# A change to a kernel

A Trainium2 kernel in raw Bass. Each change is traced through the code before it is run; then its result is given, and at the end why.

## The inputs

From the reference program:

~~~python
D_MODEL = 1024
BATCH = 1
SEQ = 1024
DEPTH = 1
CHUNK = 64
PLE_DIM = 256
EPS = 1e-6
LRU_WIDTH = D_MODEL // 2
LRU_BLOCKS = 8
LRU_BLOCK = LRU_WIDTH // LRU_BLOCKS
CONV_WIDTH = 4
LRU_C = 8.0
N_Q_HEADS = 8
N_KV_HEADS = 2
HEAD_DIM = 64
Q_GROUP = N_Q_HEADS // N_KV_HEADS
WINDOW = 128
WINDOW_CHUNKS = WINDOW // CHUNK
ATTN_WIDTH = N_Q_HEADS * HEAD_DIM
KV_WIDTH = N_KV_HEADS * HEAD_DIM
MIX_WIDTH = LRU_WIDTH + ATTN_WIDTH
IN_WIDTH = 2 * LRU_WIDTH + ATTN_WIDTH + 2 * KV_WIDTH
D_FF = 4 * D_MODEL
NEG_INF = -1e30
kernel_name = "hymba_rglru_swa_sink_alibi_block"
_drawn_inputs = setup_inputs
def setup_inputs(seed: int = 0) -> dict:
    key = jax.random.key(seed)
    ks = jax.random.split(key, 24)
    f32 = jnp.float32
    def nrm(k, shape, scale):
        return jax.random.normal(k, shape, f32) * scale
    def gain(k, shape):
        return 1.0 + 0.05 * jax.random.normal(k, shape, f32)
    a0 = jax.random.uniform(ks[10], (DEPTH, LRU_WIDTH), f32, 0.9, 0.999)
    base = a0 ** (1.0 / LRU_C)
    lam = jnp.log(base) - jnp.log1p(-base)
    return {
        "x": nrm(ks[0], (BATCH, SEQ, D_MODEL), 1.0),
        "p": nrm(ks[1], (DEPTH, BATCH, SEQ, PLE_DIM), 1.0),
        "g_mix": gain(ks[2], (DEPTH, D_MODEL)),
        "w_in": nrm(ks[3], (DEPTH, D_MODEL, IN_WIDTH), D_MODEL ** -0.5),
        "w_conv": nrm(ks[4], (DEPTH, CONV_WIDTH, LRU_WIDTH), CONV_WIDTH ** -0.5),
        "b_conv": nrm(ks[5], (DEPTH, LRU_WIDTH), 0.02),
        "w_lru_a": nrm(ks[6], (DEPTH, LRU_BLOCKS, LRU_BLOCK, LRU_BLOCK), LRU_BLOCK ** -0.5),
        "b_lru_a": nrm(ks[7], (DEPTH, LRU_WIDTH), 0.02),
        "w_lru_i": nrm(ks[8], (DEPTH, LRU_BLOCKS, LRU_BLOCK, LRU_BLOCK), LRU_BLOCK ** -0.5),
        "b_lru_i": nrm(ks[9], (DEPTH, LRU_WIDTH), 0.02),
        "lru_lambda": lam,
        "sinks": nrm(ks[11], (DEPTH, N_Q_HEADS), 0.5),
        "g_lru_out": gain(ks[12], (DEPTH, LRU_WIDTH)),
        "g_attn_out": gain(ks[13], (DEPTH, ATTN_WIDTH)),
        "w_out": nrm(ks[14], (DEPTH, MIX_WIDTH, D_MODEL), MIX_WIDTH ** -0.5),
        "g_ffn": gain(ks[15], (DEPTH, D_MODEL)),
        "w_ff1": nrm(ks[16], (DEPTH, D_MODEL, D_FF), D_MODEL ** -0.5),
        "w_ff2": nrm(ks[17], (DEPTH, D_FF, D_MODEL), D_FF ** -0.5),
        "g_ple": gain(ks[18], (DEPTH, D_MODEL)),
        "w_ple_gate": nrm(ks[19], (DEPTH, D_MODEL, D_MODEL), D_MODEL ** -0.5),
        "w_ple_proj": nrm(ks[20], (DEPTH, PLE_DIM, D_MODEL), PLE_DIM ** -0.5),
        "g_final": gain(ks[21], (D_MODEL,)),
    }
def setup_inputs(seed=0):
    import zlib
    import numpy as np
    out = dict(_drawn_inputs(seed))
    spreads = {}
    factors = {'b_lru_a': 21.369, 'b_lru_i': 8.0, 'g_ple': 25.929}
    for name, (base, spread) in spreads.items():
        noise = np.random.default_rng([zlib.crc32(name.encode()), seed]).standard_normal(out[name].shape)
        drawn = base * np.exp(spread * noise) if base else spread * noise
        out[name] = __import__('jax').numpy.asarray(drawn.astype(out[name].dtype))
    for name, factor in factors.items():
        out[name] = (out[name] * factor).astype(out[name].dtype)
    return out
~~~

## The kernel

This version passes the check below. Parts that the changes do not touch are left out, as marked.

~~~python
from contextlib import ExitStack
import numpy as np
import concourse.bass as bass
from concourse import mybir
F32 = mybir.dt.float32
F32R = mybir.dt.float32r
ALU = mybir.AluOpType
ACT = mybir.ActivationFunctionType
AX = mybir.AxisListType
P = 128
SEQ = 1024
D = 1024
KD = D // P
HALF = SEQ // 2
# ... lines 15 to 37 left out
PARTS = ((0, HALF), (HALF, HALF // 2), (HALF + HALF // 2, HALF // 2))
LAST = len(PARTS) - 1
# ... lines 40 to 52 left out
H_MIX, H_LRU, H_ATT, H_PLE = 0, 16, 24, 32
# ... lines 54 to 57 left out
GATE_TOKENS = (PARTS[0], (HALF, HALF), PARTS[1], PARTS[2])
# ... lines 59 to 63 left out
POOL_OUT, DVE_OUT = (6, 7), range(6)
LAST_HALVES = PARTS[LAST][1] // P
# ... lines 66 to 76 left out
def build(nc, x, p, vectors, gates_w, w_in, w_out, w_ff1, w_ff2, w_ple_gate, w_ple_proj, alibi, out):
    ctx = ExitStack()
    with ctx:
# ... lines 80 to 85 left out
        XT, HH, HL, WH, WL, ST = 0, 32 * KB, 64 * KB, 96 * KB, 112 * KB, 128 * KB
        T, Y, G, Q = 144 * KB, 160 * KB, 176 * KB, 192 * KB
        KV = 208 * KB
        xT = at("xT", XT, [P, KD, SEQ])
        h_hi = at("h_hi", HH, [P, KD, SEQ], F32R)
# ... lines 91 to 122 left out
        t_hi = {1: at("t1_hi", G + 8 * KB, [P, LT, HALF], F32R), 2: at("t2_hi", T, [P, LT, HALF], F32R),
                3: h_hi[:, 0:LT, 0:HALF], 4: at("t4_hi", Q + 8 * KB, [P, LT, HALF], F32R)}
# ... lines 125 to 136 left out
        r_fin = at("r_fin", KV, [P, SEQ])
# ... lines 138 to 145 left out
        for name, shape in (("r_mix", [P, SEQ]), ("ident", [P, P]), ("ones", [P, P]), ("vec", [P, NVEC]),
# ... lines 147 to 153 left out
        r_mix, ident, ones, vec = (small[n] for n in ("r_mix", "ident", "ones", "vec"))
# ... lines 155 to 158 left out
        (v_mix, v_conv, v_bconv, v_ba, v_bi, v_lam, v_lru, v_att, v_ffn, v_ple, v_fin, sink) = (
            vec[:, VEC[n]] for n in VEC)
        c_tanh, c_exp = lam[:, 4, :], lam[:, 5, :]
        bank = [ctx.enter_context(nc.psum_tensor(f"bank{i}", [P, HALF], F32)) for i in range(8)]
        x_in = [sem(f"x_in{i}") for i in range(8)]
        stage_in = [sem(f"stage_in{i}") for i in range(STAGES)]
        vec_in, gatew_in, bias_in, p_in = sem("vec_in"), sem("gatew_in"), sem("bias_in"), sem("p_in")
        pw_in, pw_high, pw_ready, pp_kept = sem("pw_in"), sem("pw_high"), sem("pw_ready"), sem("pp_kept")
        last_square = sem("last_square")
        first_w_in, first_x_in, third_x_in, last_done = (
            sem(n) for n in ("first_w_in", "first_x_in", "third_x_in", "last_done"))
        first_high, first_low = sem("first_high"), sem("first_low")
        out_ready = [sem(f"out_ready{k}") for k in range(KD)]
# ... lines 172 to 178 left out
        w_high, h_high, sq_done, rms_done, lam_exp, gates_sig, lru_tanh, lru_exp, lru_root = (
            sem(n) for n in ("w_high", "h_high", "sq_done", "rms_done", "lam_exp", "gates_sig", "lru_tanh",
# ... lines 181 to 199 left out
        fin_diagonal, fin_spread, fin_kept = (sem(n) for n in ("fin_diagonal", "fin_spread", "fin_kept"))
# ... lines 201 to 203 left out
        def half(hf):
            return slice(hf * HALF, (hf + 1) * HALF)
# ... lines 206 to 258 left out
        def gate_block(i, n):
            m = n ^ i
            return slice(m * HD, (m + 1) * HD)
        def place(s):
            return (s % 2, s // 2) if s < 4 else (s // 2, s % 2)
        def piece_free(eng, n):
            if n < 2:
                eng.wait_ge(main_done, 6 + 2 * n)
            elif n < IN_PIECES:
                eng.wait_ge(main_done, 4 * (n + 1))
            elif n < IN_PIECES + 2:
                eng.wait_ge(main_done, L0 + 8 * (n - IN_PIECES + 1))
            else:
                eng.wait_ge(main_done, A0 + 12 + 4 * (n - IN_PIECES - 2))
        def tokens(part):
            return slice(PARTS[part][0], sum(PARTS[part]))
        def span(n):
            return (half(n % 2), HALF) if n < SS_FIN else (tokens(n - SS_FIN), PARTS[n - SS_FIN][1])
        def ring_tile(ring, q):
            return ring[:, q % RING, :] if q < SQ_BY[SS_FIN] else ring[:, q % RING, 0:PARTS[LAST][1]]
        def result(k, part):
            return xT[:, k, tokens(part)]
        def cell(q):
            m, t = CELLS[q]
# ... lines 283 to 292 stand in the diff
            first = tokens(LAST).start + c * P
            return r_fin[:, first:first + P]
        def cell_square(q):
            return sq2[:, (SQ_BY[SS_FIN - 1] + q) % RING, 0:cell(q)[3]]
        def add_square(eng, n, i, ring, total):
            q = SQ_BY[n] - SQ_TILES[n] + i
            if n >= 2 and i == 0:
                eng.wait_ge(ss_done, n - 1)
            eng.wait_ge(sq_done, q + 1)
            if q >= 1:
                eng.wait_ge(sq_used, q)
            dst, src = total[:, span(n)[0]], ring_tile(ring, q)
            if i == 0:
                eng.tensor_copy(dst, src).then_inc(sq_used, 1)
            else:
                eng.tensor_tensor(dst, dst, src, ALU.add).then_inc(sq_used, 1)
        block = ctx.enter_context(nc.Block())
        @block.sync
        def _(sp):
            def load_x(i):
                hf, k = i // 4, 2 * (i % 4)
                sp.dma_start(xT[:, k:k + 2, half(hf)], x.rearrange("(k p) t -> p k t", p=P)[:, k:k + 2, half(hf)]
                             ).then_inc(x_in[i], 16)
            def load_half(s, src):
                if s >= STAGES:
                    sp.wait_ge(w_split, s - STAGES + 1)
                sp.dma_start(stage[:, s % STAGES, :], src).then_inc(stage_in[s % STAGES], 16)
            def load_piece(n, w, i):
# ... lines 321 to 327 stand in the diff
                    x_in[1] if k == 2 else third_x_in, 16)
            for s in range(1, 4):
                if s > 1:
                    load_x(s)
                load_half(s, w_in[place(s)])
            for i in range(4, 8):
                load_x(i)
            for n in range(2, IN_PIECES):
                load_piece(n, w_in, n)
                if n == 2:
                    sp.dma_start(gate_w[:, :, :, :], gates_w).then_inc(gatew_in, 16)
            load_piece(IN_PIECES, w_out, 0)
            sp.wait_ge(y_normed, LT)
            sp.dma_start(bias[:, :], alibi).then_inc(bias_in, 16)
            for i in range(1, OUT_PIECES):
                load_piece(IN_PIECES + i, w_out, i)
            load_piece(FF_FIRST, w_ff1, 0)
            load_piece(FF_FIRST + 1, w_ff2, 0)
            def load_w1(b):
                for h in range(2):
                    sp.dma_start(w_raw[:, FF_FIRST % 2, h * HP:(h + 1) * HP], w_ff1[b, h]).then_inc(w1_in, 16)
            def load_w2(b):
                sp.wait_ge(ff2_done, 16 * b)
                for h in range(2):
                    sp.dma_start(w_raw[:, (FF_FIRST + 1) % 2, h * HP:(h + 1) * HP], w_ff2[b, h]).then_inc(w2_in, 16)
            sp.wait_ge(ff1_done, 4)
            load_w1(1)
            load_w2(1)
            with sp.Fori(2, FF_BLOCKS) as b:
                sp.wait_ge(prod_done, PRODUCTS * b - PRODUCTS)
                load_w1(b)
                load_w2(b)
            sp.wait_ge(prod_done, PRODUCTS * (FF_BLOCKS - 2) + 3)
            sp.dma_start(pT[:, :, :], p.rearrange("(k q) t -> q k t", q=P)).then_inc(p_in, 16)
            for h in range(2):
                sp.dma_start(pw_raw[:, h * HP:(h + 1) * HP], w_ple_proj[0, h]).then_inc(pw_in, 16)
            sp.wait_ge(prod_done, PRODUCTS * (FF_BLOCKS - 2) + 5)
            for i in range(GATE_PIECES):
                load_half(2 * (GATE_FIRST + i), w_ple_gate[i, 0])
                if i == 0:
                    sp.wait_ge(u_scaled, 4 * (FF_BLOCKS - 1))
                load_half(2 * (GATE_FIRST + i) + 1, w_ple_gate[i, 1])
            out_tiles = out.rearrange("(k p) t -> p k t", p=P)
            for part in range(LAST):
                for pair in range(KD // 2):
                    k = 2 * pair
                    sp.wait_ge(out_ready[k], part + 1)
                    sp.wait_ge(out_ready[k + 1], part + 1)
                    sp.dma_start(out_tiles[:, k:k + 2, tokens(part)], result(slice(k, k + 2), part)
                                 ).then_inc(out_done[pair], 16)
            for run in SP_STORES:
                for k in range(run.start, run.stop):
                    sp.wait_ge(out_ready[k], LAST + 1)
                sp.dma_start(out_tiles[:, run, tokens(LAST)], result(run, LAST)).then_inc(last_done, 16)
            for pair in range(KD // 2):
                sp.wait_ge(out_done[pair], 16 * LAST)
            sp.wait_ge(last_done, 16 * (len(SP_STORES) + len(ACT_STORES)))
        @block.gpsimd
        def _(pool):
            pool.memset(ident[:, :], 0.0).then_inc(pool_chain, 1)
            pool.memset(ones[:, :], 1.0).then_inc(consts, 1)
# ... lines 389 to 401 left out
            def probs(u):
                pool.wait_ge(den_done, u + 1)
                e = prob[:, u % 2, :].rearrange("p (b k) -> p b k", k=P)
                pool.tensor_tensor(e, e, den[:, u % 2, :].unsqueeze(2).to_broadcast([P, 8, P]),
                                   ALU.mult).then_inc(p_ready, 1)
# ... lines 407 to 461 left out
                w2_low(b)
                w1_low(b + 1)
            w2_low(FF_BLOCKS - 1)
            sums(SS_PLE, sq2, acc2)
            low(2 * GATE_FIRST)
            low(2 * GATE_FIRST + 1)
            total_rest(pool, SS_PLE)
            low(2 * (GATE_FIRST + 1))
            low(2 * (GATE_FIRST + 1) + 1)
            sums(SS_PLE + 1, sq2, acc2)
            total_rest(pool, SS_PLE + 1)
            def final_add(q):
                m, t, tok, _ = cell(q)
                if m == 0:
                    pool.wait_ge(ss_done, SS_PLE + t + 1)
                pool.wait_ge(sq_done, SQ_BY[SS_FIN - 1] + q + 1)
                pool.wait_ge(sq_used, SQ_BY[SS_FIN - 1] + q)
                dst = acc2[:, tok]
                if m == 0:
                    pool.tensor_copy(dst, cell_square(q)).then_inc(sq_used, 1)
                else:
                    pool.tensor_tensor(dst, dst, cell_square(q), ALU.add).then_inc(sq_used, 1)
            for q in range(len(CELLS) - 2):
                final_add(q)
            pool.wait_ge(x_scaled, KD)
            pool.wait_ge(fin_kept, 1)
            for k in POOL_OUT:
                pool.tensor_tensor(result(k, LAST), xT[:, k, tokens(LAST)], r_fin[:, tokens(LAST)], ALU.mult
                                   ).then_inc(out_ready[k], 1)
        @block.tensor
        def _(pe):
            def passes(o, whi, wlo, hh, hl, first, last, onto=False):
                pe.matmul(o, whi, hh, start=first, stop=False, skip_group_check=onto)
                pe.matmul(o, whi, hl, start=False, stop=False, skip_group_check=onto)
                return pe.matmul(o, wlo, hh, start=False, stop=last, skip_group_check=onto)
            def group(g, n, kt, m, hf, k_h, h_first, ready, middle=None):
                cols = PIECE // kt
                o, before = main_bank(g)
                o = o[:, :]
                if before is not None:
                    pe.wait_ge(main_free, before + 1)
                for k in range(kt):
                    if ready and k == 0:
                        pe.wait_ge(w_split, 2 * n + 1)
                    if ready and k == kt // 2:
                        pe.wait_ge(w_split, 2 * n + 2)
                    if h_first is not None:
                        pe.wait_ge(h_ready, h_first + k + 1)
                    if middle is not None and k == kt // 2:
                        middle()
                    c = k * cols + m * P
                    sl = [w[:, n % 2, c:c + P] for w in (w_hi, w_lo)]
                    hh, hl = h_hi[:, k_h + k, half(hf)], h_lo[:, k_h + k, half(hf)]
                    last = passes(o, sl[0], sl[1], hh, hl, k == 0, k == kt - 1)
                last.then_inc(main_done, 1)
            def first_half():
                pe.wait_ge(first_high, 1)
                pe.wait_ge(h_high, H_MIX + 1)
                for m in range(2):
                    pe.matmul(bank[m][:, :], w_hi[:, 0, m * P:(m + 1) * P], h_hi[:, 0, half(0)], start=True,
                              stop=False)
                pe.wait_ge(first_low, 1)
                for m in range(2):
                    pe.matmul(bank[m][:, :], w_lo[:, 0, m * P:(m + 1) * P], h_hi[:, 0, half(0)], start=False,
                              stop=False)
                pe.wait_ge(h_ready, H_MIX + 1)
# ... lines 528 to 530 left out
                for s in range(4):
# ... lines 532 to 534 left out
                    for k in range(4 * h + (s == 0), 4 * h + 4):
                        if s == 0 and k == 2:
                            pe.wait_ge(w_split, 1)
                        if n == 0:
                            pe.wait_ge(h_ready, H_MIX + k + 1)
                        for m in range(2):
                            c = k * 256 + m * P
                            last = passes(bank[2 * n + m][:, :], w_hi[:, n, c:c + P], w_lo[:, n, c:c + P],
                                          h_hi[:, k, half(0)], h_lo[:, k, half(0)], k == 0, k == KD - 1)
                            if k == KD - 1:
                                last.then_inc(main_done, 1)
            def sum_rows(n, total, b):
                if n >= 1:
                    pe.wait_ge(rms_done, n)
                tok, width = span(n)
                if n in SPLIT_SUMS:
# ... lines 551 to 553 left out
                    pe.matmul(bank[b][:, 0:width], ones_r[:, :], hi, start=True, stop=False)
                    pe.matmul(bank[b][:, 0:width], ones_r[:, :], lo, start=False, stop=True).then_inc(ss_done, 1)
                else:
                    pe.wait_ge(sq_used, SQ_BY[n])
                    pe.matmul(bank[b][:, 0:width], ones[:, :], total[:, tok], start=True, stop=True
# ... lines 559 to 628 left out
            for _ in range(WARM):
                pe.matmul(bank[7][:, 0:P], ones[:, :], ones[:, :], start=True, stop=True)
            pe.wait_ge(consts, 3)
            first_half()
            for g in range(4, IN_GROUPS):
# ... lines 634 to 643 left out
                group(g, n, KD, m, hf, 0, H_MIX + KD if g == 4 else None, g >= 8 and g % 4 == 0, middle)
# ... lines 645 to 673 left out
            def product(b, i):
# ... lines 675 to 683 left out
                hh, hl = right(i, h_hi, t_hi), right(i, h_lo, t_lo)
# ... lines 685 to 689 left out
                for hf in range(2):
                    pe.wait_ge(u_ready, 4 * b + (2 * hf + 2 + RING_FREE))
                    for m in range(KD):
                        q = KD * hf + m
                        o = bank[4 + q % 4][:, :]
                        pe.wait_ge(y_added, 16 * b + (q + 1))
                        for k in range(2):
                            c = k * D + m * P
                            hh, hl = u_hi[:, k, half(hf)], u_lo[:, k, half(hf)]
                            last = passes(o, w_hi[:, n2, c:c + P], w_lo[:, n2, c:c + P], hh, hl, k == 0, k == 1)
                        last.then_inc(ff2_done, 1)
            pe.sem_inc(relu_done, 4)
            pe.sem_inc(y_added, 4)
            pe.wait_ge(rms_done, SS_ATT + 2)
            pe.wait_ge(w_split, 2 * (FF_FIRST + 1))
            for hf in range(2):
                for m in range(2):
                    pe.wait_ge(relu_done, 2 * hf + m + 1)
                pe.wait_ge(main_free, A0 + (14, 16)[hf])
                for k, m in [(k, m) for k in range(KD) for m in range(2)]:
                    if m == 0:
                        pe.wait_ge(ffn_ready, KD * hf + k + 1)
                    c = k * 256 + m * P
                    last = passes(bank[FIRST_FF[2 * hf + m]][:, :], w_hi[:, n1, c:c + P], w_lo[:, n1, c:c + P],
# ... lines 714 to 720 stand in the diff
            ff2(0)
            pe.wait_ge(relu_done, 4 + 4)
            for i in range(PRODUCTS):
                if i in (1, 2, 3, 6):
                    pe.wait_ge(t_ready[(0, 2, 1, 3, 0, 0, 4)[i]], LT)
                product(1, i)
            pe.wait_ge(w2_split, 2)
            ff2(1)
            with pe.Fori(2, FF_BLOCKS) as b:
                for i in range(PRODUCTS):
                    if i < 4:
                        pe.wait_ge((c11_read, u2_made, c12_made, c21_made)[i], b - 1)
                    product(b, i)
                pe.wait_ge(w2_split, 2 * b)
                ff2(b)
            pe.wait_ge(c11_read, FF_BLOCKS - 1)
            pe.wait_ge(u2_made, FF_BLOCKS - 1)
            pe.wait_ge(c12_made, FF_BLOCKS - 1)
            pe.wait_ge(c21_made, FF_BLOCKS - 1)
            def gate(q, middle=None):
                m, t, tok, width = cell(q)
                n = GATE_FIRST + m // 2
                if q >= 4:
                    pe.wait_ge(gate_scaled, q - 3)
                elif q < 2:
                    pe.wait_ge(pp_kept, 4 + q + 1)
                o = bank[GATE_BANKS[q % 4]][:, 0:width]
                for k in range(KD):
# ... lines 749 to 755 left out
                    last = passes(o, w_hi[:, slot(n), c:c + P], w_lo[:, slot(n), c:c + P],
                                  h_hi[:, k, tok], h_lo[:, k, tok], k == 0, k == KD - 1)
                last.then_inc(gate_done, 1)
            def project(j, m, tok, width):
# ... lines 760 to 773 left out
                for k in range(2):
                    c = k * D + m * P
                    last = passes(o[:, 0:width], pw_hi[:, c:c + P], pw_lo[:, c:c + P],
# ... lines 777 to 782 left out
            for q in range(0, len(CELLS), 2):
                gate(q)
                gate(q + 1, (lambda: sum_rows(SS_FIN + 1, acc2, 4)) if q == 16 else None)
                for i in (q, q + 1):
                    m, t, tok, width = cell(i)
                    if t > 0:
                        project(KD + LATE_CELLS.index(CELLS[i]), m, tok, width)
                if q == 2:
                    sum_rows(SS_PLE + 1, acc2, 4)
                if q == 12:
                    sum_rows(SS_FIN, acc2, 4)
            n = SS_FIN + LAST
            tok, width = span(n)
            pe.wait_ge(gate_scaled, len(CELLS) - 1)
            pe.wait_ge(sq_used, SQ_BY[n] - 2)
            pe.wait_ge(rms_done, n)
            def column_sums(c, src, first, last):
                return pe.matmul(bank[FIN_BANKS[c]][:, 0:1], src[:, c * P:(c + 1) * P], ones[:, 0:1], start=first, stop=last)
            for _ in range(WARM_END):
                pe.matmul(bank[5][:, 0:P], ones[:, :], ones[:, :], start=True, stop=True)
            for c in range(LAST_HALVES):
                column_sums(c, acc2[:, tok], True, False)
            pe.wait_ge(sq_done, SQ_BY[n] - 1)
            for c in range(LAST_HALVES):
                column_sums(c, ring_tile(sq2, SQ_BY[n] - 2), False, False)
# ... lines 808 to 817 stand in the diff
                n, h = place(s)
                act.wait_ge(stage_in[s % STAGES], stage_count(s))
                o = h * HP
                hi = w_hi[:, slot(n), o:o + HP]
                act.activation(hi, stage[:, s % STAGES, :], ACT.Copy).then_inc(w_high, 1)
            def stage_count(s):
                return 16 * (s // STAGES + 1)
            def split_high(i, src, scale, k, hf):
                dst = h_hi[:, k, half(hf)]
                if H_ATT <= i < H_PLE:
                    dst = by_chunk(dst)
                if scale is None:
                    act.activation(dst, src, ACT.Copy).then_inc(h_high, 1)
                else:
                    act.activation(dst, src, ACT.Copy, scale=scale).then_inc(h_high, 1)
            def square(q, ring, src):
                if q >= RING:
                    act.wait_ge(sq_used, q - RING + 1)
                act.activation(ring_tile(ring, q), src, ACT.Square).then_inc(sq_done, 1)
            def unit_square(u):
                act.wait_ge(o_read, u + 1)
                square(SQ_BY[SS_ATT - 1] + u, sq, qT[:, 2 * u:2 * u + 2, :, :].rearrange("p c j q -> p (c j q)"))
            def total_head(n):
                src, hi, _ = total_parts(n)
                act.wait_ge(sq_used, SQ_BY[n])
                act.activation(hi, src, ACT.Copy).then_inc(total_high, 1)
            def root(n, b, dst, width):
                act.wait_ge(ss_done, n + 1)
                tok, cols = span(n)
# ... lines 847 to 859 stand in the diff
                if hf == 0 and k == 3:
                    act.wait_ge(third_x_in, 16)
# ... lines 862 to 868 stand in the diff
            mix_high(2, 0)
            mix_square(0, 0)
            mix_high(3, 0)
            high(1)
            for k in range(1, 4):
                mix_square(k, 0)
            mix_high(4, 0)
            high(2)
            mix_high(5, 0)
            mix_square(4, 0)
            mix_high(6, 0)
            mix_square(5, 0)
            mix_high(7, 0)
            high(3)
            mix_square(6, 0)
            mix_square(7, 0)
            for k in range(KD):
                mix_high(k, 1)
                mix_square(k, 1)
                if k == 1:
                    act.activation(ones_r[:, :], ones[:, :], ACT.Copy).then_inc(ones_ready, 1)
                    total_head(SS_MIX)
            root(SS_MIX, 7, r_mix, D)
            total_head(SS_MIX + 1)
# ... lines 893 to 914 left out
            for g in range(IN_GROUPS):
# ... lines 916 to 938 left out
                if 22 <= g < 26:
# ... lines 940 to 943 left out
                    act.activation(v[:, c:c + 4, :], bank[6 + i % 2][:, :].rearrange("p (c d) -> p c d", d=P), ACT.Copy
# ... lines 945 to 964 left out
            for u in range(UNITS):
# ... lines 966 to 968 left out
                act.activation(probT[:, 0:512], bank[6][:, :], ACT.Copy).then_inc(pt0_read, 1)
                if u == 0:
                    lru_high(1)
                if u == UNITS - 1:
                    act.wait_ge(pt_done, 2 * UNITS)
                    act.activation(probT[:, 512:1024], bank[7][:, :], ACT.Copy).then_inc(pt1_read, 1)
# ... lines 975 to 999 left out
            def ffn_split(k, hf):
# ... lines 1001 to 1003 left out
                act.activation(h_hi[:, k, half(hf)], xT[:, k, half(hf)], ACT.Copy, scale=v_ffn[:, k:k + 1]
                               ).then_inc(ffn_high, 1)
            def ffn_scale(k, hf):
# ... lines 1007 to 1009 left out
                act.activation(raw_h(k, hf), xT[:, k, half(hf)], ACT.Copy, scale=v_ffn[:, k:k + 1]
                               ).then_inc(ffn_scaled, 1)
            def ffn_square(k, hf):
                act.wait_ge(main_free, A0 + 8 * hf + k + 1)
                square(SQ_BY[SS_FFN + hf] - 8 + k, sq, xT[:, k, half(hf)])
# ... lines 1015 to 1055 left out
            def t_high_part(i):
                for k in range(LT):
# ... lines 1058 to 1060 left out
                    act.activation(t_hi[i][:, k, :], t_raw[i][:, k, :], ACT.Copy).then_inc(t_high[i], 1)
            def w1_high_part(b, i):
# ... lines 1063 to 1066 left out
                act.activation(left(i, w_hi, s_hi), left(i, w_raw, s_raw), ACT.Copy).then_inc(w1_high, 1)
# ... lines 1068 to 1071 left out
            def embedding_high():
                act.wait_ge(p_in, 16)
                for i in range(4):
                    act.activation(pT_hi[:, i % 2, half(i // 2)], pT[:, i % 2, half(i // 2)], ACT.Copy
                                   ).then_inc(pp_high, 1)
                act.wait_ge(pw_in, 32)
                for h in range(2):
                    o = slice(h * HP, (h + 1) * HP)
                    act.activation(pw_hi[:, o], pw_raw[:, o], ACT.Copy).then_inc(pw_high, 1)
            def ff_block(b, last=False):
# ... lines 1082 to 1084 left out
                act.activation(relu[:, 0, :], bank[0][:, :], ACT.Copy).then_inc(p1_read, 1)
                act.wait_ge(w2_in, 32 * b)
                for h in range(2):
                    o = slice(h * HP, (h + 1) * HP)
                    act.activation(w_hi[:, (FF_FIRST + 1) % 2, o], w_raw[:, (FF_FIRST + 1) % 2, o], ACT.Copy
                                   ).then_inc(w2_high, 1)
                act.wait_ge(prod_done, done + 3)
                act.activation(relu[:, 1, :], bank[3][:, :], ACT.Copy).then_inc(p5_read, 1)
# ... lines 1093 to 1095 left out
                act.activation(late[:, 0, :], bank[0][:, :], ACT.Copy).then_inc(c11_read, 1)
# ... lines 1097 to 1117 left out
            def ple_high(k, hf):
                act.wait_ge(y_added, 4 + 16 * (FF_BLOCKS - 1) + KD * hf + k + 1)
                split_high(H_PLE + KD * hf + k, xT[:, k, half(hf)], v_ple[:, k:k + 1], k, hf)
                square(SQ_BY[SS_PLE + hf] - 8 + k, sq2, xT[:, k, half(hf)])
            def keep(m):
                act.wait_ge(ple_done, m + 1)
                act.activation(kept[:, m, :], bank[m % 4][:, :], ACT.Copy).then_inc(pp_kept, 1)
# ... lines 1125 to 1145 left out
            def final_square(q):
# ... lines 1147 to 1149 left out
                act.activation(cell_square(q), xT[:, m, tok], ACT.Square).then_inc(sq_done, 1)
            def final_scale(k):
# ... lines 1152 to 1155 left out
                x_k = xT[:, k, tokens(LAST)]
                act.activation(scaled(k), x_k, ACT.Copy, scale=v_fin[:, k:k + 1]).then_inc(x_scaled, 1)
            for q in range(len(CELLS)):
                if q in (14, 17):
                    root(SS_FIN + (q == 17), 4, r_fin, D)
                sigmoid(q)
                if q == 0:
                    total_head(SS_PLE + 1)
                if q == 3:
                    root(SS_PLE + 1, 4, r_mix, D)
                if q in (5, 7):
                    act.wait_ge(gate_done, q + 1)
                    gate_high(GATE_FIRST + 2 + (q == 7))
                if q == len(CELLS) - 1:
                    act.activation(lam[:, 2, :], ones[:, 0:LT], ACT.Sqrt)
                    final_square(q - 1)
                    final_scale(KD - 2)
                elif q % 2 == 1:
                    final_square(q - 1)
                    final_square(q)
                if 16 <= q < 19:
                    for k in (2 * (q - 16), 2 * (q - 16) + 1):
                        final_scale(k)
            for c in range(LAST_HALVES):
                act.wait_ge(ss_done, SS_FIN + LAST + c + 1)
# ... lines 1181 to 1186 stand in the diff
                act.dma_start(out.rearrange("(k p) t -> p k t", p=P)[:, run, tokens(LAST)], result(run, LAST)
                              ).then_inc(last_done, 16)
        @block.vector
        def _(dve):
            chained = [0]
            def link(ins):
                chained[0] += 1
                ins.then_inc(dve_chain, 1)
                dve.wait_ge(dve_chain, chained[0])
            def split_low(i, src, scale, k, hf):
                dve.wait_ge(h_high, i + 1)
                o, hi = h_lo[:, k, half(hf)], h_hi[:, k, half(hf)]
                if H_ATT <= i < H_PLE:
                    o, hi = by_chunk(o), by_chunk(hi)
                if scale is None:
                    dve.tensor_tensor(o, src, hi, ALU.subtract).then_inc(h_ready, 1)
                else:
                    dve.scalar_tensor_tensor(out=o, in0=src, scalar=scale, in1=hi, op0=ALU.mult,
                                             op1=ALU.subtract).then_inc(h_ready, 1)
            def w_low(s):
                n, h = place(s)
                o = h * HP
                dve.wait_ge(w_split, s)
                dve.wait_ge(w_high, s + 1)
# ... lines 1211 to 1215 left out
            def evac(g):
# ... lines 1217 to 1229 left out
                dve.tensor_tensor(dst, src, r, ALU.mult).then_inc(main_free, 1)
            def decay():
# ... lines 1232 to 1235 left out
                link(dve.tensor_tensor(z, z, e, ALU.mult))
                link(dve.tensor_tensor(z2, z, z, ALU.mult))
                link(dve.tensor_scalar(s, z2, 1.0 / 15.0, None, ALU.mult))
                for d in (13.0, 11.0, 9.0, 7.0, 5.0, 3.0):
                    link(dve.scalar_tensor_tensor(out=s, in0=s, scalar=1.0 / d, in1=z2, op0=ALU.add, op1=ALU.mult))
                link(dve.scalar_tensor_tensor(out=s, in0=s, scalar=1.0, in1=z, op0=ALU.add, op1=ALU.mult))
                link(dve.tensor_scalar(e, v_lam, -1.0, 0.0, ALU.mult, ALU.max))
                link(dve.scalar_tensor_tensor(out=s, in0=s, scalar=2.0, in1=e, op0=ALU.mult, op1=ALU.add))
                dve.tensor_scalar(c_tanh, s, 4.0, None, ALU.mult).then_inc(dve_chain, 1)
                chained[0] += 1
                dve.wait_ge(dve_chain, chained[0])
                dve.tensor_scalar(c_exp, s, -8.0, None, ALU.mult).then_inc(lam_ready, 1)
            def conv(j):
# ... lines 1249 to 1251 left out
                o, x_j = yl(j), lx(j)
                link(dve.tensor_scalar(o, x_j, v_conv[:, 12 + j:13 + j], v_bconv[:, j:j + 1], ALU.mult, ALU.add))
                for s in (1, 2, 3):
                    c = 4 * (3 - s) + j
                    ins = dve.scalar_tensor_tensor(out=o[:, s:], in0=x_j[:, 0:SEQ - s], scalar=v_conv[:, c:c + 1],
                                                   in1=o[:, s:], op0=ALU.mult, op1=ALU.add)
                    if s < 3:
                        link(ins)
                    else:
                        ins.then_inc(conv_done, 1)
            def decays(j):
                dve.wait_ge(lru_exp, j + 1)
                link(dve.scalar_tensor_tensor(out=lru_u[:, :], in0=lru_r[:, :], scalar=1.0, in1=lru_u[:, :],
                                              op0=ALU.add, op1=ALU.mult))
                link(dve.tensor_scalar(lru_r[:, :], lru_u[:, :], -1.0, 1.0, ALU.mult, ALU.add))
                link(dve.scalar_tensor_tensor(out=lru_u[:, :], in0=lru_r[:, :], scalar=1.0, in1=lru_u[:, :],
                                              op0=ALU.add, op1=ALU.mult))
                dve.tensor_scalar(lru_u[:, :], lru_u[:, :], 1e-34, None, ALU.max).then_inc(lru_m2, 1)
                dve.wait_ge(conv_done, j + 1)
                dve.wait_ge(gates_done, 4 * j + 4)
                link(dve.tensor_tensor(yl(j), lru_i[:, :], yl(j), ALU.mult))
            def states(j):
                dve.wait_ge(lru_root, j + 1)
                link(dve.tensor_tensor(yl(j), yl(j), lru_u[:, :], ALU.mult))
# ... lines 1276 to 1285 stand in the diff
            mix_low(1, 0)
            dve.wait_ge(w_high, 1)
            dve.tensor_tensor(w_lo[:, 0, QP:HP], stage[:, 0, QP:HP], w_hi[:, 0, QP:HP], ALU.subtract
                              ).then_inc(w_split, 1)
            mix_low(2, 0)
            add_square(dve, SS_MIX, 0, sq, acc)
            mix_low(3, 0)
            w_low(1)
            for k in range(1, 4):
                add_square(dve, SS_MIX, k, sq, acc)
            mix_low(4, 0)
            w_low(2)
            mix_low(5, 0)
            add_square(dve, SS_MIX, 4, sq, acc)
            mix_low(6, 0)
            add_square(dve, SS_MIX, 5, sq, acc)
            mix_low(7, 0)
            w_low(3)
            add_square(dve, SS_MIX, 6, sq, acc)
            add_square(dve, SS_MIX, 7, sq, acc)
            dve.scalar_tensor_tensor(out=lam[:, 0, :], in0=v_lam, scalar=-1.0, in1=v_lam, op0=ALU.mult,
                                     op1=ALU.max).then_inc(lam_abs, 1)
            link(dve.tensor_scalar(nsink[:, :], sink, -1.0, None, ALU.mult))
            for k in range(KD):
# ... lines 1310 to 1324 left out
            def multiply_y(j):
                dve.wait_ge(gelu_done, j + 1)
                dve.wait_ge(state_done, j + 1)
                dve.tensor_tensor(yl(j), yl(j), gl[:, j, :], ALU.mult).then_inc(y_done, 1)
            def norm_y(hf):
                for j in range(LT):
                    dve.wait_ge(sq_done, SQ_BY[SS_LRU + hf] - 3 + j)
                    dve.scalar_tensor_tensor(out=yl(j)[:, half(hf)], in0=yl(j)[:, half(hf)],
                                             scalar=v_lru[:, j:j + 1], in1=r_lru[:, half(hf)],
                                             op0=ALU.mult, op1=ALU.mult).then_inc(y_normed, 1)
# ... lines 1335 to 1338 left out
            def softmax_front(u):
# ... lines 1340 to 1342 left out
                for g in range(NKV):
                    dve.wait_ge(s_done, 2 * u + g + 1)
                    dve.scalar_tensor_tensor(
# ... lines 1346 to 1348 left out
                        op0=ALU.mult, op1=ALU.add).then_inc(s_read, 1)
# ... lines 1350 to 1357 left out
                link(dve.scalar_tensor_tensor(out=nm, in0=nm, scalar=-1.0, in1=nsink[:, :], op0=ALU.mult,
# ... lines 1359 to 1369 left out
            def add_l(g):
                n, hf, m = g // 8, (g % 8) // 4, g % 4
                dve.wait_ge(main_done, L0 + g + 1)
                dst = xT[:, 4 * n + m, half(hf)]
# ... lines 1374 to 1408 left out
            def att_norm(hf, tiles=range(LT)):
                for j in tiles:
                    dve.wait_ge(sq_done, SQ_BY[SS_ATT + hf])
                    dve.scalar_tensor_tensor(out=q_tile(j, hf), in0=q_tile(j, hf), scalar=v_att[:, j:j + 1],
                                             in1=by_chunk(r_mix[:, half(hf)]), op0=ALU.mult, op1=ALU.mult
# ... lines 1414 to 1458 left out
            def add_a(g):
                hf, k = g // 8, g % 8
                dve.wait_ge(main_done, A0 + g + 1)
                dst = xT[:, k, half(hf)]
                dve.tensor_tensor(dst, main_bank(A0 + g)[0][:, :], dst, ALU.add).then_inc(main_free, 1)
            def ffn_low(k, hf):
                dve.wait_ge(ffn_high, KD * hf + k + 1)
                dve.scalar_tensor_tensor(out=h_lo[:, k, half(hf)], in0=xT[:, k, half(hf)], scalar=v_ffn[:, k:k + 1],
                                         in1=h_hi[:, k, half(hf)], op0=ALU.mult, op1=ALU.subtract
# ... lines 1468 to 1497 left out
            def first_relu(j):
# ... lines 1499 to 1501 left out
                dve.scalar_tensor_tensor(out=relu[:, j % 2, :], in0=bank[FIRST_FF[j]][:, :], scalar=0.0,
                                         in1=r_ffn[:, half(j // 2)], op0=ALU.max, op1=ALU.mult
# ... lines 1504 to 1532 left out
            def relu_scale(c, hf):
                return dve.scalar_tensor_tensor(out=c, in0=c, scalar=0.0, in1=r_ffn[:, half(hf)], op0=ALU.max,
                                                op1=ALU.mult).then_inc(u_scaled, 1)
# ... lines 1536 to 1570 left out
            def add_ff(b, q):
                hf, m = q // KD, q % KD
                dve.wait_ge(ff2_done, 16 * b + (q + 1))
                dst = xT[:, m, half(hf)]
# ... lines 1575 to 1609 left out
            for q in range(16):
# ... lines 1611 to 1620 left out
                elif q >= KD:
                    k = q - KD
                    split_low(H_PLE + k, xT[:, k, half(0)], v_ple[:, k:k + 1], k, 0)
            for i in range(6):
                split_low(H_PLE + KD + i, xT[:, i, half(1)], v_ple[:, i:i + 1], i, 1)
            invert(SS_PLE, r_mix)
            def gate_scale(q):
                _, _, tok, width = cell(q)
# ... lines 1629 to 1631 left out
                dve.tensor_tensor(gt[:, q % 2, 0:width], bank[GATE_BANKS[q % 4]][:, 0:width], r_mix[:, tok], ALU.mult
                                  ).then_inc(gate_scaled, 1)
            def gate_add(q):
                m, t, tok, width = cell(q)
                g, x_q = gt[:, q % 2, 0:width], xT[:, m, tok]
# ... lines 1637 to 1640 left out
                else:
                    j = KD + LATE_CELLS.index(CELLS[q])
                    dve.wait_ge(ple_done, j + 1)
                    projected = bank[2 + j % 2][:, 0:width]
                dve.tensor_tensor(g, projected, g, ALU.mult).then_inc(x_gated, 1)
                dve.wait_ge(x_gated, 2 * q + 1)
                dve.tensor_tensor(x_q, x_q, g, ALU.add).then_inc(x_gated, 1)
            def out_tile(k, part):
                dve.scalar_tensor_tensor(out=result(k, part), in0=xT[:, k, tokens(part)], scalar=v_fin[:, k:k + 1],
                                         in1=r_fin[:, tokens(part)], op0=ALU.mult, op1=ALU.mult
                                         ).then_inc(out_ready[k], 1)
            for q in range(0, len(CELLS), 2):
                gate_scale(q)
                if q == 0:
                    for i in range(6, KD):
                        split_low(H_PLE + KD + i, xT[:, i, half(1)], v_ple[:, i:i + 1], i, 1)
                if q == 14:
                    invert(SS_FIN, r_fin)
# ... lines 1659 to 1667 left out
                if q == 16:
                    invert(SS_FIN + 1, r_fin)
                gate_add(q)
                gate_add(q + 1)
                if q == 2:
                    invert(SS_PLE + 1, r_mix)
                if q in (4, 6):
                    for h in range(2):
                        w_low(2 * (GATE_FIRST + 2 + (q == 6)) + h)
                if q == 14:
                    for k in (0, 1):
                        out_tile(k, 0)
                if q == 16:
                    out_tile(5, 0)
            q = len(CELLS) - 1
            x_last = xT[:, cell(q)[0], cell(q)[2]]
            dve.wait_ge(x_gated, 2 * (q + 1))
            dve.wait_ge(sq_used, SQ_BY[SS_FIN - 1] + q - 1)
            dve.tensor_tensor(cell_square(q), x_last, x_last, ALU.mult).then_inc(last_square, 1)
            for k in range(2, KD - 2):
                out_tile(k, 1)
            dve.wait_ge(rms_done, SS_FIN + LAST + LAST_HALVES)
            columns = lam[:, 3, 0:LAST_HALVES]
            dve.reciprocal(columns, columns).then_inc(fin_ready, 1)
            dve.wait_ge(fin_ready, 1)
            for c in range(LAST_HALVES):
                dve.tensor_scalar(fin_diag(c), ident[:, :], fin_column(c), None, ALU.mult).then_inc(fin_diagonal, 1)
# ... lines 1695 to 1703 stand in the diff
                                  ).then_inc(out_ready[k], 1)
def kernel(**inputs):
    import concourse.bacc as bacc
    from concourse.bass_utils import run_bass_kernel_spmd
    f = {n: np.asarray(a) for n, a in inputs.items()}
    def pieces(w, kt):
        rows, cols = w.shape
        c = PIECE // kt
        w = w.reshape(rows // (kt * P), 2, kt // 2, P, cols // c, c)
        return np.ascontiguousarray(w.transpose(0, 4, 1, 3, 2, 5).reshape(-1, 2, P, HP))
    heads = np.arange(ATT).reshape(NKV, NQ // NKV, HD).transpose(1, 0, 2).ravel()
    w_in = f["w_in"][0]
    o2, o3 = 2 * LRU, 2 * LRU + ATT
    w_in = np.concatenate([w_in[:, :o2], w_in[:, o3:], w_in[:, o2:o3][:, heads]], axis=1)
    w_out = np.concatenate([f["w_out"][0][:LRU], f["w_out"][0][LRU:][heads]], axis=0)
    gates_w = np.zeros((P, 2, LT, P), np.float32)
    for i, n in enumerate(("w_lru_a", "w_lru_i")):
        for j in range(LT):
            for b in range(2):
                gates_w[b * HD:(b + 1) * HD, i, j, b * HD:(b + 1) * HD] = f[n][0, 2 * j + b]
    sinks = f["sinks"][0].reshape(NKV, 1, 2, 2).repeat(2, axis=1).transpose(3, 0, 1, 2).reshape(2, 1, 8).repeat(
        HD, axis=1).reshape(P, 8)
    columns = {n: f[n].reshape(-1, P).T for n in VEC if n != "sinks"}
    columns["g_attn_out"] = f["g_attn_out"][0][heads].reshape(-1, P).T
    columns["sinks"] = sinks
    arrays = {
        "x": np.ascontiguousarray(f["x"][0].T),
        "p": np.ascontiguousarray(f["p"][0, 0].T),
        "vectors": np.ascontiguousarray(np.concatenate([columns[n] for n in VEC], axis=1)),
# ... lines 1733 to 1752 left out
~~~

## The check

Each version is built for the chip and then run in the instruction-level simulator with its race detector on. The run must end, and the outputs must be finite and agree with the reference within bounds. A version can fail by a data race, a semaphore race, a deadlock, NaN or inf, wrong values, a read of memory that it has not written, or a refusal by the build. The simulator fills memory that was never written with NaN and refuses most reads of bytes that still belong to an earlier tile.

## Change 1, to the kernel above

~~~diff
--- before.py
+++ after.py
@@ -283,10 +283,7 @@
             first, width = GATE_TOKENS[t]
             return m, t, slice(first, first + width), width
         def scaled(k):
-            width = PARTS[LAST][1]
-            if k in POOL_OUT:
-                return xT[:, k, tokens(LAST)]
-            return bank[(7, 0, 1)[k // 2]][:, k % 2 * width:(k % 2 + 1) * width]
+            return xT[:, k, tokens(LAST)]
         def fin_column(c):
             return lam[:, 3, c:c + 1]
         def fin_diag(c):
@@ -321,7 +318,7 @@
                 for h in range(2):
                     load_half(2 * n + h, w[i, h])
             sp.dma_start(stage[:, 0, 0:QP], w_in[0, 0, :, 0:QP]).then_inc(first_w_in, 16)
-            sp.dma_start(xT[:, 1, half(0)], x[P:2 * P, half(0)]).then_inc(x_in[0], 16)
+            sp.dma_start(vec[:, :], vectors).then_inc(vec_in, 16)
             sp.dma_start(stage[:, 0, QP:HP], w_in[0, 0, :, QP:HP]).then_inc(stage_in[0], 16)
             for k in (2, 3):
                 sp.dma_start(xT[:, k, half(0)], x[k * P:(k + 1) * P, half(0)]).then_inc(
@@ -714,7 +711,7 @@
                                   h_hi[:, k, half(hf)], h_lo[:, k, half(hf)], k == 0, k == KD - 1)
                     if k == KD - 1:
                         last.then_inc(ff1_done, 1)
-                    if hf == 0 and m == 1 and k == 6:
+                    if hf == 1 and m == 1 and k == 0:
                         sum_rows(SS_FFN + 1, acc, 7)
             pe.wait_ge(rms_done, SS_FFN + 2)
             pe.wait_ge(w_split, 2 * (FF_FIRST + 2))
@@ -808,10 +805,11 @@
             pe.wait_ge(last_square, 1)
             for c in range(LAST_HALVES):
                 column_sums(c, ring_tile(sq2, SQ_BY[n] - 1), False, True).then_inc(ss_done, 1)
-            for c in range(LAST_HALVES):
-                pe.wait_ge(fin_diagonal, c + 1)
-                pe.matmul(bank[6][:, c * P:(c + 1) * P], ones[:, :], fin_diag(c), start=True, stop=True
-                          ).then_inc(fin_spread, 1)
+            for b in (6, 7):
+                for c in range(LAST_HALVES):
+                    pe.wait_ge(fin_diagonal, c + 1)
+                    pe.matmul(bank[b][:, c * P:(c + 1) * P], ones[:, :], fin_diag(c), start=True, stop=True
+                              ).then_inc(fin_spread, 1)
         @block.scalar
         def _(act):
             def high(s):
@@ -847,13 +845,12 @@
                 act.activation(dst[:, tok], bank[b][:, 0:cols], ACT.Sqrt, bias=eps[:, 0:1],
                                scale=1.0 / width).then_inc(rms_done, 1)
             act.dma_start(xT[:, 0, half(0)], x[0:P, half(0)]).then_inc(first_x_in, 16)
-            act.dma_start(vec[:, :], vectors).then_inc(vec_in, 16)
+            act.dma_start(xT[:, 1, half(0)], x[P:2 * P, half(0)]).then_inc(x_in[0], 16)
             act.wait_ge(consts, 3)
             act.activation(lam[:, 2, :], ones[:, 0:LT], ACT.Square)
             act.wait_ge(first_w_in, 16)
             act.activation(w_hi[:, 0, 0:QP], stage[:, 0, 0:QP], ACT.Copy).then_inc(first_high, 1)
             act.wait_ge(vec_in, 16)
-            act.wait_ge(first_x_in, 16)
             def mix_high(k, hf):
                 if (k % 2 == 0) if hf or k > 1 else (k == 1):
                     act.wait_ge(x_in[4 * hf + k // 2], 16)
@@ -862,7 +859,7 @@
                 split_high(H_MIX + KD * hf + k, xT[:, k, half(hf)], v_mix[:, k:k + 1], k, hf)
             def mix_square(k, hf):
                 square(KD * hf + k, sq, xT[:, k, half(hf)])
-            mix_high(0, 0)
+            act.wait_ge(h_high, H_MIX + 1)
             mix_high(1, 0)
             act.wait_ge(stage_in[0], 16)
             act.activation(w_hi[:, 0, QP:HP], stage[:, 0, QP:HP], ACT.Copy).then_inc(w_high, 1)
@@ -1181,6 +1178,8 @@
                 act.activation(fin_column(c), bank[FIN_BANKS[c]][:, 0:1], ACT.Sqrt, bias=eps[:, 0:1], scale=1.0 / D
                                ).then_inc(rms_done, 1)
             final_scale(KD - 1)
+            act.wait_ge(fin_spread, 2 * LAST_HALVES)
+            act.activation(r_fin[:, tokens(LAST)], bank[7][:, 0:PARTS[LAST][1]], ACT.Copy).then_inc(fin_kept, 1)
             for run in ACT_STORES:
                 for k in range(run.start, run.stop):
                     act.wait_ge(out_ready[k], LAST + 1)
@@ -1276,10 +1275,12 @@
                 dve.tensor_tensor_scan(yl(j), lru_r[:, :], yl(j), 0.0, ALU.mult, ALU.add).then_inc(state_done, 1)
             dve.memset(kT[:, 0:PAD], 0.0).then_inc(pads_ready, 1)
             dve.memset(vT[:, 0:PAD], 0.0).then_inc(pads_ready, 1)
+            dve.wait_ge(vec_in, 16)
+            dve.wait_ge(first_x_in, 16)
+            dve.tensor_scalar(h_hi[:, 0, half(0)], xT[:, 0, half(0)], v_mix[:, 0:1], None, ALU.mult).then_inc(h_high, 1)
             dve.wait_ge(first_high, 1)
             dve.tensor_tensor(w_lo[:, 0, 0:QP], stage[:, 0, 0:QP], w_hi[:, 0, 0:QP], ALU.subtract
                               ).then_inc(first_low, 1)
-            dve.wait_ge(vec_in, 16)
             def mix_low(k, hf):
                 split_low(H_MIX + KD * hf + k, xT[:, k, half(hf)], v_mix[:, k:k + 1], k, hf)
             mix_low(0, 0)
@@ -1695,9 +1696,7 @@
             for k in range(KD - 2, KD):
                 out_tile(k, 1)
             dve.wait_ge(fin_spread, LAST_HALVES)
-            r_last = r_fin[:, tokens(LAST)]
-            dve.tensor_copy(r_last, bank[6][:, 0:PARTS[LAST][1]]).then_inc(fin_kept, 1)
-            dve.wait_ge(fin_kept, 1)
+            r_last = bank[6][:, 0:PARTS[LAST][1]]
             dve.wait_ge(x_scaled, KD - 2)
             for k in DVE_OUT:
                 dve.tensor_tensor(result(k, LAST), scaled(k), r_last, ALU.mult
~~~

### Trace

1. Hunks in order.
 - `scaled(k)`: always `xT[:, k, tokens(LAST)]`; banks 7, 0, 1 drop out for k 0..5.
 - SP start: the `xT[:, 1]` load (`x_in[0]`) gives way to the `vec` load (`vec_in`).
 - PE: `sum_rows(SS_FFN + 1, acc, 7)` moves from hf 0, k 6 to hf 1, k 0.
 - PE end: `fin_diag` is spread into banks 6 and 7, so `fin_spread` reaches 4.
 - ACT start: it loads `xT[:, 1]`, loses its `first_x_in` wait and `mix_high(0, 0)`, and waits `h_high` 1.
 - ACT end: it copies bank 7 to `r_fin[:, tokens(LAST)]` and increments `fin_kept`.
 - DVE start: `tensor_scalar` writes `h_hi[:, 0, half(0)]` and increments `h_high`.
 - DVE end: the copy to `r_fin` and the `fin_kept` increment and wait go; `r_last` is bank 6.

2. Startup loads. `x_in[0]` still receives 16 once, now from ACT's queue, and `mix_high(1, 0)` takes the k == 1 branch and waits for it. `vec_in` receives 16 once, and ACT and DVE each wait for it before reading `v_mix`. The issuing queue changes no address.

3. `h_high` now has two incrementing engines. Can ACT's increment meet a wait meant for DVE's? DVE waits `vec_in` and `first_x_in`, writes tile 0 and increments to 1. ACT's first increment is `mix_high(1, 0)`, placed after `act.wait_ge(h_high, H_MIX + 1)`. The value 1 can therefore come only from DVE, and 2 onward only from ACT. `mix_low(0, 0)` reads DVE's own write behind `dve.wait_ge(h_high, 1)`. PE waits for 1 too.

4. Does ACT still see `xT[:, 0]` before `mix_square(0, 0)`? Its direct `first_x_in` wait is gone, but `h_high` 1 follows DVE's wait on that semaphore. The order holds transitively. For deadlock: ACT issues both loads and `first_high` before waiting on DVE, and DVE's new instruction needs only DMAs. No cycle forms. The operand shape is a [P, 1] pointer scalar with an SBUF input and output, legal on VectorE.

5. The moved row sum. Bank 7 would conflict if `FIRST_FF[2]` or `FIRST_FF[3]` were 7. Before the change, a sum placed in bank 7 during hf 0 had no printed `rms_done` wait before hf 1's matmuls, so the printed order gives no sign of such a reuse; the constant itself is left out. A cycle would need ACT or DVE to finish `root(SS_FFN + 1)` before producing `ffn_ready` 9. The lines that place those calls (1015 to 1055, 1468 to 1497) are left out, so this stays a residual risk.

6. In-place scaling. `final_scale(k)` for k 0..5 runs at q = 16, 17, 18. Token ranges fit 8 cells of t 0, 4 of t 1, 4 of t 2 and 4 of t 3, 20 in all, on the reading that t 3 holds m 4..7 at q 16..19. At q = 17 ACT squares cells 16 and 17 (m 4, 5), and at q = 18 it scales k 4, 5. Squares therefore precede the overwrite in ACT's program order, and `final_scale` waits on `sq_done` for them. `out_tile(k, 1)` touches only `tokens(1)`, which is disjoint. DVE waits `x_scaled` 6 before reading k 0..5.

7. Banks 6 and 7 at the end. PE does bank 6 c 0, bank 6 c 1, bank 7 c 0, bank 7 c 1, giving `fin_spread` 1, 2, 3, 4. DVE waits for 2 and reads only bank 6; ACT waits for 4 and reads only bank 7. DVE and ACT share no bank here, and each reads behind its wait for PE's writes. The second `start=True` in a bank clears bits and keeps data, as the Trainium skill's PSUM page says, and nothing accumulates afterwards. Bank 7 held scaled tiles from q = 16 in the old code, so no gate used it then. The DVE multiply has one PSUM input, which is the permitted number.

8. The new ACT copy. `final_scale(KD - 1)` comes first, then the wait for 4, then the write of `r_fin` and `fin_kept` 1. DVE's `fin_diagonal` needs only earlier `rms_done`, so there is no cycle. Pool reads `r_fin` after `fin_kept`, so that read is ordered.

9. What else did the old `fin_kept` order? DVE's old sequence was: `fin_diagonal` twice, `for k in range(KD - 2, KD): out_tile(k, 1)`, wait `fin_spread`, then `tensor_copy` with `.then_inc(fin_kept, 1)`. VectorE is strict FIFO, so `fin_kept` 1 came after DVE's `out_tile(6, 1)` and `out_tile(7, 1)`. Pool waited for it before its own `.then_inc(out_ready[k], 1)` on k 6 and 7.

10. The new chain into Pool: `fin_kept` ← ACT copy ← `fin_spread` 4 ← PE matmuls ← `fin_diagonal` 2 ← DVE. The `fin_diagonal` increments come before `out_tile(6, 1)` and `out_tile(7, 1)` in DVE's program. Does another wait of Pool cover them? `pool.wait_ge(x_scaled, KD)` comes from ACT's `final_scale(7)`, which follows `ss_done` for the last columns and thus `last_square`, also earlier on DVE. The `final_add` waits are on squares. None covers the two tiles.

11. Values on `out_ready[6]`: DVE part 0 gives 1. Then DVE's part 1 increment and Pool's `LAST` increment are unordered. SP waits `sp.wait_ge(out_ready[k], part + 1)`, that is 2 for part 1, and then stores `tokens(1)` of tiles 6 and 7. If Pool's multiply lands first, the value 2 means `LAST` is ready while `tokens(1)` may still be unscaled. The same holds for `out_ready[7]`. On ordinary timing DVE's two tiles probably finish before two more matmuls, an ACT copy and a Pool multiply, so values would likely be right, but no semaphore states that.

12. Tiles 0..5 are safe: both increments come from DVE in queue order. The stores of `LAST` wait for 3, which needs all three increments regardless of order.

13. Weighing. Startup, in-place scaling and the bank split close. The row-sum move rests partly on hidden lines. The definite defect in the printed code is the wait for 2 on `out_ready[6]` and `out_ready[7]`, which either DVE's or Pool's increment can now meet, since `fin_kept` moved to ACT. The unordered store read is its consequence; the ambiguous semaphore is the cause and should be reported first. The forecast is a semaphore race.

Verdict before the run: it fails with a semaphore race (chance of passing: 12 in 100).

### Result

The version failed with a semaphore race.

~~~text
SemaphoreRace: Pool (I-619) increments semaphore 133:out_ready6 from 2 to 3 and is not ordered after SP (I-262)'s wait for it >= 2, which can be met by DVE (I-5923) (incremented it to 2) and also by this update: on hardware the wait may pass after either.
~~~

## Trying a fix

Step 11 found this: Pool's `LAST` increment takes `out_ready6` from 2 to 3, unordered with DVE's part 1 increment and SP's wait for 2. `out_ready[7]` has the same slip. Pool must wait for both tiles' DVE increments before adding its own.

~~~diff
--- before.py
+++ after.py
@@ -484,4 +484,5 @@
             pool.wait_ge(fin_kept, 1)
             for k in POOL_OUT:
+                pool.wait_ge(out_ready[k], LAST)
                 pool.tensor_tensor(result(k, LAST), xT[:, k, tokens(LAST)], r_fin[:, tokens(LAST)], ALU.mult
                                    ).then_inc(out_ready[k], 1)
~~~

`LAST` is 2, and only DVE's two `out_tile` calls can bring tiles 6 and 7 to 2. Pool's increment then follows both counted increments, so SP's wait for 2 is unambiguous. DVE's tiles need nothing from Pool's final multiply, so no cycle forms. The run already reached the final stage, which leaves mainly a later bank 7 or store hazard, or wrong values, as risk. Chance of passing: 90 in 100.

The patched version passed the check.

The run confirms that the wait removes the race on tiles 6 and 7. It proves no other hunk alone, and the patched version was not run on a chip. The patch cures the fault. It gives up any overlap of Pool's last two multiplies with the DVE part 1 tiles they now wait for; a separate semaphore for Pool's tiles would be another place. That DVE supplies their part 0 increments rests on left-out lines.

## Why change 1 failed

For a wait for at least a count, an increment that it did not count is safe when ordered after the wait, or after the increments that the wait counted. The message names the first of these; the added Pool wait supplies the second. Before the change, `fin_kept` protected these lines, because DVE signalled it behind its own part 1 tiles.

By the code, a chip could store unscaled `tokens(1)`; the usual timing may hide this.

The trace in hindsight. The forecast was right. Steps 9 to 11 decided it, and they hold.

Step 5 left open the moved `sum_rows(SS_FFN + 1, acc, 7)`, resting on left-out lines. Step 6 took the order of `CELLS` from a reading, step 7 inferred gate bank use, and step 11 took the part 0 tiles of 6 and 7 from left-out lines. The patched version keeps those edits and passes as a whole, in the simulator only; none of those hunks was tested alone.

In step 11 the early store is a consequence of the same missing order, and the patch removes it too.

To carry over. When the signal that releases one engine moves to another engine, list the earlier instructions that the old signal also ordered. Where two engines increment one semaphore, check for each wait that every increment it does not count is ordered after the wait, or after the increments that it counts.
